# A change to a kernel

A Trainium2 kernel in raw Bass. Each change is traced through the code before it is run; then its result is given, and at the end why.

## The inputs

From the reference program:

~~~python
D_MODEL = 1024
BATCH = 1
SEQ = 256
DEPTH = 2
D_FF = 2816
DN_ALPHA = (2.0 * DEPTH) ** 0.25
DN_BETA = (8.0 * DEPTH) ** -0.25
LN_EPS = 1e-5
N_MOD = 9
RG_WIDTH = D_MODEL
RG_BLOCKS = 16
RG_BLOCK = RG_WIDTH // RG_BLOCKS
CONV_W = 4
RG_C = 8.0
GLA_HEADS = 4
GLA_DK = (D_MODEL // 2) // GLA_HEADS
GLA_DV = D_MODEL // GLA_HEADS
GLA_RANK = 16
GLA_TAU = 16.0
GLA_CHUNK = 64
EVEN_SPLITS = (RG_WIDTH, RG_WIDTH, GLA_HEADS * GLA_DK, GLA_HEADS * GLA_DK,
               GLA_HEADS * GLA_DV, GLA_HEADS * GLA_DV, GLA_RANK)
EVEN_OFFSETS = tuple(int(o) for o in np.cumsum(EVEN_SPLITS)[:-1])
EVEN_IN = sum(EVEN_SPLITS)
EVEN_MIX = RG_WIDTH + GLA_HEADS * GLA_DV
MLA_HEADS = 8
MLA_NOPE = 128
MLA_ROPE = 64
MLA_V = 128
MLA_Q_RANK = 256
MLA_KV_RANK = 128
MLA_QBLOCK = 128
ROPE_THETA = 10000.0
ODD_IN = MLA_Q_RANK + MLA_KV_RANK + MLA_ROPE
N_EVEN = (DEPTH + 1) // 2
N_ODD = DEPTH // 2
F32 = jnp.float32
N_HEADS = 8
KV_HEADS = 2
GROUP = N_HEADS // KV_HEADS
HEAD_DIM = 64
def setup_inputs(seed=0):
    out = dict(first_inputs(seed))
    for name, value in second_inputs(seed + 1).items():
        if name != "x":
            out[name + "_2"] = value
    return out
def setup_inputs(seed=0):
    import zlib
    import numpy as np
    out = dict(_drawn_inputs(seed))
    spreads = {}
    factors = {'mod_b': 5.397,
     'conv_b': 8.0,
     'rg_ba': 8.0,
     'rg_bx': 8.0,
     'gla_wa2': 3.506,
     'gla_ba': 8.0,
     'gla_norm_g': 8.0,
     'q_norm_g': 8.0,
     'kv_norm_g': 8.0,
     'rel_bias_2': 8.0,
     'norm_ffn1_2': 5.476,
     'norm_mix_2': 6.219,
     'q_norm_2': 8.0,
     'k_norm_2': 8.0,
     'sink_2': 8.0,
     'conv_b_2': 12.871,
     'conv_ln_g_2': 19.174,
     'conv_ln_b_2': 26.691,
     'norm_ffn2_2': 6.118,
     'norm_pe_2': 200.0}
    for name, (base, spread) in spreads.items():
        noise = np.random.default_rng([zlib.crc32(name.encode()), seed]).standard_normal(out[name].shape)
        drawn = base * np.exp(spread * noise) if base else spread * noise
        out[name] = __import__('jax').numpy.asarray(drawn.astype(out[name].dtype))
    for name, factor in factors.items():
        out[name] = (out[name] * factor).astype(out[name].dtype)
    return out
~~~

## The kernel

This version passes the check below. Parts that the changes do not touch are left out, as marked.

~~~python
import math
from contextlib import ExitStack
import numpy as np
import concourse.bass as bass
from concourse import mybir
F32 = mybir.dt.float32
F32R = mybir.dt.float32r
I32 = mybir.dt.int32
ALU = mybir.AluOpType
ACT = mybir.ActivationFunctionType
AX_X = mybir.AxisListType.X
P = 128
T = 256
D = 1024
DM = D // P
DFF = 2816
DEPTH = 2
PAIRS = DFF // T
# ... lines 19 to 21 left out
RAW = 4
SPLIT = 2
# ... lines 24 to 28 left out
HEADS_G, DK, DV = 4, 128, 256
CHUNK = 64
# ... lines 31 to 43 left out
NBLK = START + 4 * (FFN_A + FFN_B) + EVEN_A + EVEN_B + ODD_A + ODD_M + ODD_B \
    + 2 * (2 * (FFN_A + FFN_B) + WIN_A + 2 + 2 + 4 + 4 + 1)
WINDOW_AT = [NBLK - 190 + 33, NBLK - 95 + 33]
# ... lines 47 to 51 left out
POOL_FROM, POOL_TO = 6, 18
PARAMS = [("c", 8), ("mod_b", NVEC * 8), ("ln_g", 48), ("ln_b", 48), ("conv_w", 32), ("conv_b", 8),
# ... lines 54 to 61 stand in the diff
for _name, _n in PARAMS:
    AT[_name] = (NPAR, _n)
    NPAR += _n
def build(nc, xT, stream, start, mods, params, wbd, wa2, pT, pos, masks, onehot, rb, toep, outT):
    with ExitStack() as ctx:
# ... lines 67 to 70 left out
        def sem(name):
            return ctx.enter_context(nc.semaphore(name))
# ... lines 73 to 76 left out
        u_hi = sb("u_hi", [P, DM, T], F32R)
        u_lo = sb("u_lo", [P, DM, T], F32R)
        h_hi = sb("h_hi", [P, 2 * PAIRS, T], F32R)
        h_lo = sb("h_lo", [P, 2 * PAIRS, T], F32R)
        sc = sb("sc", [P, 44, T])
# ... lines 82 to 91 left out
        rstd = sb("rstd", [P, 2, T])
# ... lines 93 to 101 left out
        hank = modmem[:, 0:MODRING, :].rearrange("p a n -> p (a n)").rearrange("p (h n) -> p h n", h=8)
# ... lines 103 to 109 stand in the diff
            .rearrange("p (c n) -> p c n", c=4)
        acc = ps("acc", [P, 4, 512])
        ab = ps("ab", [P, 2, 512])
        mb = ps("mb", [P, 2, 512])
        acc8 = acc[:].rearrange("p b (m t) -> p (b m) t", m=2)
        def v2(bank):
            return bank.rearrange("p (m t) -> p m t", m=2)
        raw_ready = [sem(f"raw_ready{i}") for i in range(RAW)]
        hi_ready = sem("hi_ready")
        lo_ready = sem("lo_ready")
        blk_done = sem("blk_done")
        bank_evac = [sem("bank_evac0"), sem("bank_evac1")]
        prod_ready = sem("prod_ready")
        hhi_ready = sem("hhi_ready")
        h_ready = sem("h_ready")
        acc_done = sem("acc_done")
# ... lines 126 to 142 left out
        var_ready = sem("var_ready")
        std_ready = sem("std_ready")
# ... lines 145 to 150 left out
        rinv_ready = sem("rinv_ready")
# ... lines 152 to 158 left out
        dve_chain = sem("dve_chain")
# ... lines 160 to 192 left out
        rvar_ps = sem("rvar_ps")
# ... lines 194 to 208 left out
        olo_ready = sem("olo_ready")
# ... lines 210 to 212 left out
        hank_in = sem("hank_in")
# ... lines 214 to 219 stand in the diff
        cpad_ready = sem("cpad_ready")
# ... lines 221 to 225 left out
        cstd_ready = sem("cstd_ready")
        cn2_ready = sem("cn2_ready")
# ... lines 228 to 230 left out
        sig_ready = sem("sig_ready")
        m1_ready = sem("m1_ready")
        comb_ready = sem("comb_ready")
        combhi_ready = sem("combhi_ready")
        comblo_ready = sem("comblo_ready")
        p_in = sem("p_in")
        phi_ready = sem("phi_ready")
        plo_ready = sem("plo_ready")
        out_done = sem("out_done")
        block = ctx.enter_context(nc.Block())
        def at(n, it, per=RAW):
            return n if it is None else it * per + n
# ... lines 243 to 245 left out
        Z, UF = 0, 8
# ... lines 247 to 263 left out
        def _(pool):
# ... lines 265 to 308 left out
            for h in range(8):
# ... lines 310 to 317 stand in the diff
                    nc.gpsimd.tensor_tensor(gated, gated, r, ALU.mult).then_inc(g2_ready, 1)
                n[0] += PAIRS
            def split_window(l):
                g = WINDOW_AT[l] + POOL_FROM
                pool.wait_ge(lo_ready, g)
                for b in range(g, WINDOW_AT[l] + POOL_TO):
                    pool.wait_ge(hi_ready, b - START + 1)
# ... lines 325 to 333 stand in the diff
            a = [0]
            links = [0]
            ph = [0]
            cnt = {"norm": 0, "var": 0, "uf": 0, "x": 0, "h": 0}
            def link(ins):
                links[0] += 1
                ins.then_inc(act_chain, 1)
                act.wait_ge(act_chain, links[0])
            def split_hi(n, it=None):
                if n >= NBLK:
                    return
                act.wait_ge(raw_ready[n % RAW], at(16 * (n // RAW + 1), it, 16))
                if n - START >= SPLIT:
                    act.wait_ge(blk_done, at(n - START - SPLIT + 1, it))
                nc.scalar.activation(whi[:, n % SPLIT, :], raw[:, n % RAW, :], ACT.Copy).then_inc(hi_ready, 1)
            def done(n, it=None):
                act.wait_ge(blk_done, at(n - START + 1, it))
# ... lines 351 to 356 left out
            def skip():
                a[0] += 1
                split_hi(g[0] + SPLIT)
                g[0] += 1
# ... lines 361 to 369 left out
            def ffn(pair):
                with act.Fori(0, 5) as it:
                    for j in range(2):
                        pair(g[0], j, j, it)
                g[0] += 20
                a[0] += 20
                pair(g[0], 0, 10, None)
                g[0] += 2
                a[0] += 2
                with act.Fori(0, 2) as it:
                    for j in range(RAW):
                        split_hi(g[0] + j + SPLIT, it)
                for j in range(8, FFN_B - 1):
                    split_hi(g[0] + j + SPLIT)
                g[0] += FFN_B
                ph[0] += 1
            def b_blocks(n):
                for i in range(n):
                    if i < n - 1:
                        split_hi(g[0] + SPLIT)
                    g[0] += 1
                ph[0] += 1
# ... lines 392 to 398 left out
            def square_pairs(src, ready, base, n=4):
                for q in range(n):
# ... lines 401 to 410 stand in the diff
                for m in range(DM):
                    if m % 2 == 0:
                        acc_wait(m // 2)
                    nc.scalar.activation(sc[:, Z + m, :], acc8[:, m, :], ACT.Copy, scale=gatec[:, m:m + 1])\
# ... lines 415 to 421 stand in the diff
                    act.wait_ge(n_ready, 4 * n + m // 2 + 1)
                    nc.scalar.activation(sc[:, UF + m, :], sc[:, Z + m, :], ACT.Identity,
                                         bias=bcol[:, m:m + 1], scale=gcol[:, m:m + 1]).then_inc(y_ready, 1)
                for q in range(4):
                    act.wait_ge(y_ready, 16 * n + 8 + 2 * q + 2)
                    nc.scalar.activation(u_hi[:, 2 * q:2 * q + 2, :], sc[:, UF + 2 * q:UF + 2 * q + 2, :],
                                         ACT.Copy).then_inc(uhi_ready, 1)
            def norm2(l, which):
                gc = AT["norms2"][0] + 16 * which + 8 * l
                def lead(q):
                    act.wait_ge(xg_ready, cnt["uf"] + q + 1)
                    nc.scalar.activation(u_hi[:, 2 * q:2 * q + 2, :], sc[:, UF + 2 * q:UF + 2 * q + 2, :],
                                         ACT.Copy).then_inc(uhi_ready, 1)
                for q in range(4):
                    act.wait_ge(x_ready, cnt["x"] + q + 1)
                    for m in (2 * q, 2 * q + 1):
                        ins = nc.scalar.activation(sc[:, UF + m, :], x[:, m, :], ACT.Copy,
                                                   scale=par[:, gc + m:gc + m + 1])
# ... lines 440 to 446 left out
                    catch_up()
# ... lines 448 to 454 stand in the diff
                act.wait_ge(bank_evac[b], at((a[0] + 2 * k) // 2 + 1, it, 2))
                nc.scalar.activation(gated, gated, ACT.Silu).then_inc(silu_ready, 1)
                split_hi(n + 2 * k + 1 + SPLIT, it)
                act.wait_ge(bank_evac[1 - b], at((a[0] + 2 * k + 1) // 2 + 1, it, 2))
                o = bass.ds(at(2 * j, it, 4), 2)
                nc.scalar.activation(h_hi[:, o, :], prod, ACT.Copy).then_inc(hhi_ready, 1)
            def gate_blocks(func, n):
                for i in range(n):
# ... lines 463 to 465 left out
                    nc.scalar.activation(gated, v2(ab[:, b, :]), func).then_inc(bank_evac[b], 1)
# ... lines 467 to 472 left out
            def even():
# ... lines 474 to 520 left out
                nc.scalar.activation(sc[:, 40:44, :].rearrange("p a n -> p (a n)"),
                                     acc[:, 0:2, :].rearrange("p a n -> p (a n)"), ACT.Copy).then_inc(ket_ready, 1)
                for h in range(HEADS_G):
                    act.wait_ge(o_ps, h + 1)
                    nc.scalar.activation(sc[:, 16 + 2 * h:18 + 2 * h, :], v2(mb[:, h % 2, :]), ACT.Copy).then_inc(o_ready, 1)
# ... lines 526 to 532 stand in the diff
                b_blocks(EVEN_B)
            def attend(n, i, scale, sinks):
                causal_ = sinks is None
                if i < 8:
# ... lines 537 to 540 left out
                    for qb in range(2):
                        w = P if causal_ and qb == 0 else T
                        ins = nc.scalar.activation(pb[:, qb, 0:w], mb[:, k % 2, qb * T:qb * T + w], ACT.Exp,
                                                   scale=scale, bias=small[:, s + qb:s + qb + 1],
                                                   accum_out=small[:, s + 2 + qb:s + 3 + qb])
                    if not causal_:
                        ins = nc.scalar.activation(small[:, s + 4:s + 6], small[:, s:s + 2], ACT.Exp,
                                                   bias=col("sink_2", 8 * sinks + i))
# ... lines 549 to 556 left out
                if 2 <= i <= 9:
                    h = i - 2
                    k = n + h
                    if causal_:
                        act.wait_ge(pv_ps, k + 1)
                        nc.scalar.activation(h_hi[:, h, :], acc[:, 2 + k % 2, 0:T], ACT.Copy).then_inc(ohi_ready, 1)
# ... lines 563 to 566 left out
            def odd():
                act.dma_start(posi, pos).then_inc(rope_in, 16)
                act.dma_start(causal, masks[:, 0:512]).then_inc(rope_in, 16)
                evac(ACT.Copy, sc[:, 32:34, :], v2(ab[:, a[0] % 2, :]))
                evac(ACT.Copy, sc[:, 34:36, :], v2(ab[:, a[0] % 2, :]))
                evac(ACT.Copy, sc[:, 36, :], ab[:, a[0] % 2, 0:T])
                act.wait_ge(bank_evac[(a[0] - 1) % 2], (a[0] - 1) // 2 + 1)
# ... lines 574 to 581 stand in the diff
                act.wait_ge(ang_ready, 1)
                nc.scalar.activation(sc[:, 29, :], sc[:, 40, :], ACT.Sin)
                nc.scalar.activation(sc[:, 30, :], sc[:, 41, :], ACT.Sin).then_inc(trig_ready, 1)
                done(g[0])
                nc.scalar.activation(sc[:, 0:8, :], acc8, ACT.Copy).then_inc(up_evac, 1)
# ... lines 587 to 592 left out
                nc.scalar.activation(sc[:, 8:16, :], acc8, ACT.Copy).then_inc(up_evac, 1)
# ... lines 594 to 601 left out
            def window(l):
# ... lines 603 to 610 left out
                nc.scalar.activation(small[:, 8:10], mb[:, 0, 0:2], ACT.Copy).then_inc(rcol_ready, 1)
                act.wait_ge(rcol_ready, l + 1)
                done(g[0])
                for t in range(2):
                    ins = nc.scalar.activation(sc[:, 22, t * P:t * P + P], ab[:, a[0] % 2, t * T:t * T + P], ACT.Copy,
                                               scale=small[:, 8 + t:9 + t])
                ins.then_inc(bank_evac[a[0] % 2], 1)
                tick()
                act.wait_ge(bank_evac[(a[0] - 2) % 2], (a[0] - 2) // 2 + 1)
                nc.scalar.activation(sc[:, 32:38, :], sc[:, 16:22, :], ACT.Square).then_inc(wsq_ready, 1)
                for j in range(12):
                    split_hi(g[0] + SPLIT)
                    if j == 0:
# ... lines 624 to 632 stand in the diff
                    elif j >= 4:
                        act.wait_ge(bank_evac[a[0] % 2], a[0] // 2 + 1)
                        o = 2 * (j - 4)
                        nc.scalar.activation(sc[:, o:o + 2, :], sc[:, o:o + 2, :], ACT.Sigmoid).then_inc(sig_ready, 1)
                    tick()
                    if j >= 1:
                        attend(8 + 8 * l, j - 1, 1.0, l)
# ... lines 640 to 647 stand in the diff
                                               bias=col("conv_ln_b_2", 4 * l + i), scale=col("conv_ln_g_2", 4 * l + i))
# ... lines 649 to 655 stand in the diff
                    act.wait_ge(comb_ready, 4 * l + q + 1)
                    nc.scalar.activation(u_hi[:, 2 * q:2 * q + 2, :], sc[:, 2 * q:2 * q + 2, :], ACT.Copy)\
                        .then_inc(combhi_ready, 1)
                catch_up()
                b_blocks(4)
# ... lines 661 to 672 stand in the diff
                act.dma_start(sc[:, 8 + 8 * k:16 + 8 * k, :].rearrange("p a n -> p (a n)"), start[:, k, :])\
# ... lines 674 to 683 left out
            for m in range(DM):
                ins = nc.scalar.activation(sc[:, UF + m, :], x[:, m, :], ACT.Identity,
                                           bias=bcol[:, m:m + 1], scale=gcol[:, m:m + 1])
# ... lines 687 to 713 left out
        def _(dve):
# ... lines 715 to 719 left out
            def link(ins):
                links[0] += 1
                ins.then_inc(dve_chain, 1)
                dve.wait_ge(dve_chain, links[0])
            def split_lo(n, it=None):
                if n >= NBLK:
                    return
                dve.wait_ge(hi_ready, at(n - START + 1, it))
                nc.vector.tensor_tensor(wlo[:, n % SPLIT, :], raw[:, n % RAW, :],
                                        whi[:, n % SPLIT, :].bitcast(F32), ALU.subtract).then_inc(lo_ready, 1)
            def done(n, it=None):
                dve.wait_ge(blk_done, at(n - START + 1, it))
# ... lines 732 to 736 left out
            def b_blocks(n):
                for i in range(n):
                    if i < n - 1:
                        split_lo(g[0] + SPLIT)
                    g[0] += 1
                ph[0] += 1
# ... lines 743 to 749 left out
            def ffn_pair(n, k, j, it):
                b = (a[0] + 2 * k) % 2
# ... lines 752 to 764 stand in the diff
                nc.vector.tensor_tensor(gated, v2(ab[:, b, :]), rstd[:, 0, :].unsqueeze(1).broadcast_to([P, 2, T]),
                                        ALU.mult).then_inc(bank_evac[b], 1)
# ... lines 767 to 778 stand in the diff
                        pair(g[0], j, j, it)
                g[0] += 20
                a[0] += 20
                cnt["hhi"] += 10
                cnt["g2"] += 10
                pair(g[0], 0, 10, None)
                g[0] += 2
                a[0] += 2
                cnt["hhi"] += 1
                cnt["g2"] += 1
                if pair is ffn_pair:
                    cnt["g2"] = 0
                with dve.Fori(0, 2) as it:
                    for j in range(RAW):
                        split_lo(g[0] + j + SPLIT, it)
                for j in range(8, FFN_B - 1):
                    split_lo(g[0] + j + SPLIT)
                g[0] += FFN_B
                ph[0] += 1
                if mod is not None:
                    mod_cols(mod, 0.5)
# ... lines 800 to 812 left out
            def u_lo_pairs(q):
                cnt["uhi"] += 1
                dve.wait_ge(uhi_ready, cnt["uhi"])
                nc.vector.tensor_tensor(u_lo[:, 2 * q:2 * q + 2, :], sc[:, UF + 2 * q:UF + 2 * q + 2, :],
                                        u_hi[:, 2 * q:2 * q + 2, :].bitcast(F32), ALU.subtract).then_inc(u_ready, 1)
            def inv_std():
                cnt["std"] += 1
                dve.wait_ge(std_ready, cnt["std"])
                link(nc.vector.reciprocal(rstd[:, 0, :], rstd[:, 0, :]))
            def norm1(n):
# ... lines 823 to 827 left out
                mean = mb[:, 0, 0:T].unsqueeze(1).broadcast_to([P, 2, T])
# ... lines 829 to 835 stand in the diff
                r = rstd[:, 0, :].unsqueeze(1).broadcast_to([P, 2, T])
                for q in range(4):
                    zq = sc[:, Z + 2 * q:Z + 2 * q + 2, :]
                    nc.vector.tensor_tensor(zq, zq, r, ALU.mult).then_inc(n_ready, 1)
# ... lines 840 to 850 left out
            def norm2(l, which, scale=None, add=None):
                for q in range(4):
                    if scale is not None:
                        x_update(q, scale, add)
                    if q:
                        u_lo_pairs(q - 1)
# ... lines 857 to 865 stand in the diff
                xq = x[:, 2 * q:2 * q + 2, :]
                if add is None:
                    nc.vector.scalar_tensor_tensor(out=xq, in0=v2(acc[:, q, :]), scalar=scale, in1=xq,
# ... lines 869 to 873 left out
            def scaled_evac(out):
                done(g[0])
                nc.vector.tensor_tensor(out, v2(ab[:, a[0] % 2, :]), rstd[:, 0, :].unsqueeze(1).broadcast_to([P, 2, T]),
                                        ALU.mult).then_inc(bank_evac[a[0] % 2], 1)
# ... lines 878 to 954 left out
                nc.vector.tensor_tensor(s8, s8, col("chunkmask", 0, 128).unsqueeze(1).broadcast_to([P, 8, P]),
                                        ALU.mult).then_inc(sct_ready, 1)
# ... lines 957 to 1024 left out
                link(nc.vector.tensor_scalar(an, an, col("freq"), None, ALU.mult))
# ... lines 1026 to 1052 left out
                link(nc.vector.tensor_scalar(sc[:, 29, :], sc[:, 29, :], col("sign"), None, ALU.mult))
# ... lines 1054 to 1078 left out
            def window(l):
# ... lines 1080 to 1101 left out
                for j in range(12):
# ... lines 1103 to 1108 left out
                    a[0] += 1
# ... lines 1110 to 1116 stand in the diff
                            ins = nc.vector.scalar_tensor_tensor(out=sc[:, 16 + i, :], in0=sc[:, 16 + i, :], scalar=gc,
# ... lines 1118 to 1131 left out
                    if i >= 2:
# ... lines 1133 to 1149 stand in the diff
                    ins = nc.vector.tensor_tensor(sc[:, 2 * q:2 * q + 2, :], v2(acc[:, q, :]), sc[:, 2 * q:2 * q + 2, :],
                                                  ALU.mult)
# ... lines 1152 to 1176 stand in the diff
            for k in range(DM):
# ... lines 1178 to 1181 left out
                for v in range(2):
                    if k < START:
                        src = raw[:, k, D * v:D * v + D]
                    else:
                        at4 = 8 + 8 * (k - START) + 4 * v
                        src = sc[:, at4:at4 + 4, :].rearrange("p a n -> p (a n)")
# ... lines 1188 to 1238 left out
        def _(pe):
# ... lines 1240 to 1286 left out
            def t_block(cols=T):
                n, an = g[0], a[0]
                split_ready(n)
                pe.wait_ge(bank_evac[an % 2], an // 2)
                wh = whi[:, n % SPLIT, :].rearrange("p (k c) -> p k c", k=DM)
                wl = wlo[:, n % SPLIT, :].rearrange("p (k c) -> p k c", k=DM)
                for t in range(2):
                    for k in range(DM):
                        ins = mm3(ab[:, an % 2, t * T:t * T + cols], wh[:, k, 0:cols], wl[:, k, 0:cols],
                                  u_hi[:, k, t * P:t * P + P], u_lo[:, k, t * P:t * P + P], k == 0, k == DM - 1, False)
# ... lines 1297 to 1307 stand in the diff
                                  xh[:, xk, :], xl[:, xk, :], first and k == 0 and m % 2 == 0, last and k == 1)
                    if last and m % 2 and m < DM - 1:
                        ins.then_inc(acc_done, 1)
                ins.then_inc(blk_done, 1)
            def b_static(xh, xl, n, mod=None):
                for i in range(n):
                    if i == n - 1 and mod is not None:
                        mod_use(mod)
                    b_block(g[0], xh, xl, 2 * i, None, i == 0, i == n - 1)
                    g[0] += 1
            def mod_use(n):
                v = 3 if n < 5 else 1
                for i in range(v):
# ... lines 1321 to 1327 stand in the diff
                if behind is not None:
                    behind()
                a_static(1)
                with pe.Fori(0, 5) as it:
                    for j in range(RAW):
                        a_block(g[0] + j, a[0] + j, it)
                g[0] += 20
                a[0] += 20
                pe.wait_ge(h_ready, cnt["h"] + 1)
                b_block(g[0], h_hi, h_lo, 0, None, True)
                with pe.Fori(0, 2) as it:
                    for j in range(RAW):
                        pe.wait_ge(h_ready, at(cnt["h"] + 2 + j, it))
                        b_block(g[0] + 1 + j, h_hi, h_lo, 2 + 2 * j, it)
                g[0] += 9
                for i in (9, 10):
                    if i == FFN_B - 1 and mod is not None:
                        mod_use(mod)
                    pe.wait_ge(h_ready, cnt["h"] + i + 1)
                    b_block(g[0], h_hi, h_lo, 2 * i, None, False, i == FFN_B - 1)
                    g[0] += 1
                cnt["h"] += FFN_B
# ... lines 1350 to 1356 stand in the diff
                sums(sc[:, UF:UF + 8, :], DM, sq_ready, cnt["sq"], mb[:, 1, 0:T], 2, var_ready)
                cnt["sq"] += 4
            def squares():
                sums(sc[:, Z:Z + 8, :], DM, sq_ready, cnt["sq"], mb[:, 1, 0:T], 2, var_ready)
# ... lines 1361 to 1365 left out
            def even():
# ... lines 1367 to 1435 left out
                pe.wait_ge(osq_ready, 1)
# ... lines 1437 to 1443 stand in the diff
                pe.wait_ge(h_ready, cnt["h"])
                b_static(h_hi, h_lo, EVEN_B, 1)
            def attend(n, i, qk, v, sinks):
# ... lines 1447 to 1465 left out
                if 2 <= i <= 9:
# ... lines 1467 to 1476 left out
                    else:
                        if h >= 4:
                            pe.wait_ge(olo_ready, 8 + 4 * sinks + h // 2 - 1)
# ... lines 1480 to 1484 left out
            def odd():
                first_block()
# ... lines 1487 to 1495 stand in the diff
                pe.wait_ge(up_evac, 1)
                b_block(g[0], u_hi, u_lo, 0, None, True, True)
# ... lines 1498 to 1525 left out
            def window(l):
# ... lines 1527 to 1539 left out
                    ins = nc.tensor.matmul(out, col("headones", 0, 128), sc[:, 32 + i, :], start=True, stop=True)
# ... lines 1541 to 1546 left out
                for j in range(1, 12):
                    a_static(1)
                    if j == 1:
                        pe.wait_ge(wqk_ready, 2 + l)
                        pe.wait_ge(hank_in, 128)
# ... lines 1552 to 1570 stand in the diff
                a_static(3)
                pe.wait_ge(plo_ready, l + 1)
                b_static(h_hi, h_lo, 1)
            pe.wait_ge(params_in, 16)
            pe.wait_ge(startsum, 1)
            for v in range(2):
# ... lines 1577 to 1583 stand in the diff
                norm1(3 * l)
# ... lines 1585 to 1614 left out
def lay_out(i):
# ... lines 1616 to 1625 left out
    def ffn(w1, w2):
        for c in range(0, DFF, T):
            blocks.append(down(w1[:, c:c + T]))
            blocks.append(down(w1[:, DFF + c:DFF + c + T]))
        ups(w2)
# ... lines 1631 to 1678 left out
    rows = np.arange(P)
    half = 32
    freqs = (np.float32(10000.0) ** (-np.arange(half, dtype=np.float32) / np.float32(half))).astype(np.float32)
    chunkmask = ((rows[:, None] // CHUNK == rows[None] // CHUNK) & (rows[:, None] <= rows[None])).astype(np.float32)
    tri = np.where(rows[None] <= rows[:, None], 0.0, NEG).astype(np.float32)
    scanmask = np.broadcast_to((np.arange(T) % CHUNK != 0).astype(np.float32), (P, T))
    parts = {
# ... lines 1686 to 1689 left out
        "norms2": np.concatenate([cols(i[k]) for k in ("norm_ffn1_2", "norm_mix_2", "norm_ffn2_2", "norm_pe_2")], 1),
        "q_norm_2": np.concatenate([i["q_norm_2"]] * 2, 1).T, "k_norm_2": np.concatenate([i["k_norm_2"]] * 2, 1).T,
        "sink_2": np.broadcast_to(i["sink_2"].reshape(1, 16), (P, 16)),
# ... lines 1693 to 1701 stand in the diff
    wbd = np.zeros((P, 2, DM, P), np.float32)
# ... lines 1703 to 1726 left out
~~~

## The check

Each version is built for the chip and then run in the instruction-level simulator with its race detector on. The run must end, and the outputs must be finite and agree with the reference within bounds. A version can fail by a data race, a semaphore race, a deadlock, NaN or inf, wrong values, a read of memory that it has not written, or a refusal by the build. The simulator fills memory that was never written with NaN and refuses most reads of bytes that still belong to an earlier tile. The race detector takes semaphore waits and drains, with what follows from them, as order. Queue order serves between TensorE's matmuls and transposes, except in the row-tile case below; on another engine it does not order a compute instruction's write after an earlier compute instruction's read, whatever the distance. It also counts as data races, when nothing orders them, two engines on one PSUM bank and 32-partition quadrant, reads included; two matmuls from different row tiles of one tiling mode into one bank and quadrant; and two Pool instructions in which different Q7 cores both read or both write the same 16 partitions, the cores being counted from each operand's start partition. A wait on an engine's compute instruction covers its earlier compute instructions. Most reads of SBUF or PSUM bytes last written under another tensor's name are refused, padding included.

## Change 1, to the kernel above

~~~diff
--- before.py
+++ after.py
@@ -54,8 +54,8 @@
           ("rg_ba", 8), ("rg_bx", 8), ("rg_lam", 8), ("gla_ba", 4), ("gla_norm_g", 2),
           ("q_norm_g", 2), ("kv_norm_g", 1), ("norms2", 64), ("q_norm_2", 2), ("k_norm_2", 2),
           ("sink_2", 16), ("conv_w_2", 2 * TAPS * 4), ("conv_b_2", 8), ("conv_ln_g_2", 8),
-          ("conv_ln_b_2", 8), ("freq", 1), ("sign", 1), ("eps5", 1), ("eps6", 1), ("one", 1),
-          ("ident", 128), ("flip", 128), ("ones", 128), ("headones", 128), ("chunkmask", 128)]
+          ("conv_ln_b_2", 8), ("freq", 1), ("sign", 1), ("eps5", 1), ("eps6", 1), ("epsc", 1), ("one", 1), ("minushalf", 1),
+          ("ident", 128), ("flip", 128), ("meanones", 128), ("headones", 128), ("chunkmask", 128)]
 X_UPDATES = 4 + 2 * 4 * 4
 AT = {}
 NPAR = 0
@@ -103,7 +103,7 @@
         def col(name, i=0, n=1):
             return par[:, AT[name][0] + i:AT[name][0] + i + n]
         ident = col("ident", 0, 128)
-        ones = col("ones", 0, 128)
+        meanones = col("meanones", 0, 128)
         def turned(k):
             return sc[:, 32 + 2 * (k % 2):34 + 2 * (k % 2), :].rearrange("p a n -> p (a n)")
         cpad = sc[:, 23:28, :].rearrange("p a n -> p (a n)")[:, 0:4 * (T + 2 * PAD)]\
@@ -214,6 +214,8 @@
         oneh_in = sem("oneh_in")
         wsq_ready = sem("wsq_ready")
         wvar_ps = sem("wvar_ps")
+        wvar_sb = sem("wvar_sb")
+        cvar_sb = sem("cvar_sb")
         wstd_ready = sem("wstd_ready")
         wqk_ready = sem("wqk_ready")
         cgate_ready = sem("cgate_ready")
@@ -310,8 +312,13 @@
                 pool.dma_start(hank[:, h, :], bass.AP(toep.tensor, h * 512, [[1, P], [1, 384]]))\
                     .then_inc(hank_in, 16)
             n = [0]
-            def ffn(first):
-                pool.wait_ge(rinv_ready, first)
+            def rinv(i):
+                pool.wait_ge(std_ready, 6 + i + 1)
+                nc.gpsimd.tensor_tensor(rstd[:, 0, :], rstd[:, 0, :], col("minushalf").broadcast_to([P, T]), ALU.pow)\
+                    .then_inc(rinv_ready, 1)
+            def ffn(i):
+                rinv(i)
+                pool.wait_ge(rinv_ready, i + 1)
                 r = rstd[:, 0, :].unsqueeze(1).broadcast_to([P, 2, T])
                 with pool.Fori(0, PAIRS) as it:
                     pool.wait_ge(silu_ready, at(n[0] + 1, it, 1))
@@ -325,9 +332,18 @@
                     nc.gpsimd.tensor_tensor(wlo[:, b % SPLIT, :], raw[:, b % RAW, :],
                                             whi[:, b % SPLIT, :].bitcast(F32), ALU.subtract).then_inc(lo_ready, 1)
             for l in range(DEPTH):
-                ffn(4 * l + 1)
+                ffn(4 * l)
+                rinv(4 * l + 1)
+                pool.wait_ge(wvar_sb, l + 1)
+                nc.gpsimd.tensor_tensor(sc[:, 32:38, :], sc[:, 32:38, :],
+                                        col("minushalf").unsqueeze(1).broadcast_to([P, 6, T]), ALU.pow)\
+                    .then_inc(wstd_ready, 1)
                 split_window(l)
-                ffn(4 * l + 3)
+                pool.wait_ge(cvar_sb, l + 1)
+                nc.gpsimd.tensor_tensor(rstd[:, 1, :], rstd[:, 1, :], col("minushalf").broadcast_to([P, T]), ALU.pow)\
+                    .then_inc(cstd_ready, 1)
+                ffn(4 * l + 2)
+                rinv(4 * l + 3)
         @block.scalar
         def _(act):
             g = [START]
@@ -401,10 +417,10 @@
                     act.wait_ge(ready, base + q + 1)
                     nc.scalar.activation(sc[:, UF + 2 * q:UF + 2 * q + 2, :], src[:, 2 * q:2 * q + 2, :],
                                          ACT.Square).then_inc(sq_ready, 1)
-            def std(scale, eps):
+            def std():
                 cnt["var"] += 1
                 act.wait_ge(var_ready, cnt["var"])
-                nc.scalar.activation(rstd[:, 0, :], mb[:, 1, 0:T], ACT.Sqrt, bias=col(eps), scale=scale)\
+                nc.scalar.activation(rstd[:, 0, :], mb[:, 1, 0:T], ACT.Sqrt, bias=col("eps5"))\
                     .then_inc(std_ready, 1)
             def norm1(n):
                 act.wait_ge(modcol_ready, n + 1)
@@ -415,7 +431,7 @@
                         .then_inc(y_ready, 1)
                 catch_up()
                 square_pairs(sc[:, Z:Z + 8, :], zc_ready, 4 * n)
-                std(1.0 / D, "eps5")
+                std()
                 if n == 5:
                     return
                 for m in range(DM):
@@ -448,7 +464,9 @@
                 for q in range(4):
                     nc.scalar.activation(sc[:, Z + 2 * q:Z + 2 * q + 2, :], x[:, 2 * q:2 * q + 2, :],
                                          ACT.Square).then_inc(sq_ready, 1)
-                std(1.0 / D, "eps6")
+                cnt["var"] += 1
+                act.wait_ge(var_ready, cnt["var"])
+                nc.scalar.activation(rstd[:, 0, :], mb[:, 1, 0:T], ACT.Identity, bias=col("eps6")).then_inc(std_ready, 1)
             def ffn2_pair(n, k, j, it):
                 b = (a[0] + 2 * k) % 2
                 split_hi(n + 2 * k + SPLIT, it)
@@ -526,7 +544,7 @@
                 act.wait_ge(o_ready, HEADS_G)
                 nc.scalar.activation(sc[:, 32:40, :], sc[:, 16:24, :], ACT.Square).then_inc(osq_ready, 1)
                 act.wait_ge(ovar_ps, 1)
-                nc.scalar.activation(sc[:, 8:12, :], acc8[:, 0:4, :], ACT.Sqrt, bias=col("eps5"), scale=1.0 / DV)\
+                nc.scalar.activation(sc[:, 8:12, :], acc8[:, 0:4, :], ACT.Sqrt, bias=col("eps5"), scale=D / DV)\
                     .then_inc(ostd_ready, 1)
                 gate_blocks(ACT.Gelu_apprx_tanh, 4)
                 gate_blocks(ACT.Silu, 4)
@@ -574,8 +592,8 @@
                 act.wait_ge(bank_evac[a[0] % 2], (a[0] - 2) // 2 + 1)
                 nc.scalar.activation(sc[:, 37:40, :], sc[:, 32:35, :], ACT.Square).then_inc(rsq_ready, 1)
                 act.wait_ge(rvar_ps, 1)
-                nc.scalar.activation(rstd[:, 0, :], mb[:, 0, 0:T], ACT.Sqrt, bias=col("eps5"), scale=1.0 / 256)
-                nc.scalar.activation(rstd[:, 1, :], mb[:, 0, T:2 * T], ACT.Sqrt, bias=col("eps5"), scale=1.0 / 128)\
+                nc.scalar.activation(rstd[:, 0, :], mb[:, 0, 0:T], ACT.Sqrt, bias=col("eps5"), scale=D / 256)
+                nc.scalar.activation(rstd[:, 1, :], mb[:, 0, T:2 * T], ACT.Sqrt, bias=col("eps5"), scale=D / 128)\
                     .then_inc(rstd_act, 1)
                 act.wait_ge(cn_ready, 1)
                 nc.scalar.activation(u_hi[:, 0:3, :], sc[:, 37:40, :], ACT.Copy).then_inc(cnhi_ready, 1)
@@ -624,9 +642,9 @@
                         act.wait_ge(wvar_ps, l + 1)
                         for i in range(3):
                             bank = [mb[:, 0, :], mb[:, 1, :], acc[:, 0, :]][i]
-                            ins = nc.scalar.activation(sc[:, 32 + 2 * i:34 + 2 * i, :], v2(bank), ACT.Sqrt,
-                                                       bias=col("eps6"), scale=1.0 / 64)
-                        ins.then_inc(wstd_ready, 1)
+                            ins = nc.scalar.activation(sc[:, 32 + 2 * i:34 + 2 * i, :], v2(bank), ACT.Identity,
+                                                       bias=col("eps6"))
+                        ins.then_inc(wvar_sb, 1)
                     elif j in (1, 3):
                         act.wait_ge(bank_evac[a[0] % 2], a[0] // 2 + 1)
                         nc.scalar.activation(gated, gated, ACT.Sigmoid).then_inc(csig_ready, 1)
@@ -640,8 +658,8 @@
                 act.wait_ge(czc_ready, l + 1)
                 nc.scalar.activation(sc[:, 36:40, :], sc[:, 28:32, :], ACT.Square).then_inc(csq_ready, 1)
                 act.wait_ge(cvar_ps, l + 1)
-                nc.scalar.activation(rstd[:, 1, :], mb[:, 1, 0:T], ACT.Sqrt, bias=col("eps5"), scale=1.0 / 512)\
-                    .then_inc(cstd_ready, 1)
+                nc.scalar.activation(rstd[:, 1, :], mb[:, 1, 0:T], ACT.Identity, bias=col("epsc")).then_inc(cvar_sb, 1)
+                b_blocks(2)
                 act.wait_ge(cn2_ready, l + 1)
                 for i in range(4):
                     ins = nc.scalar.activation(sc[:, 36 + i, :], sc[:, 28 + i, :], ACT.Silu,
@@ -649,7 +667,6 @@
                 ins.then_inc(csilu_ready, 1)
                 act.wait_ge(csilu_ready, l + 1)
                 nc.scalar.activation(h_hi[:, 4:8, :], sc[:, 36:40, :], ACT.Copy).then_inc(chi_ready, 1)
-                b_blocks(2)
                 catch_up()
                 b_blocks(2)
                 for q in range(4):
@@ -661,12 +678,15 @@
             def extra(l):
                 act.dma_start(sc[:, 32:34, :], pT[l]).then_inc(p_in, 16)
                 for i in range(4):
-                    act.wait_ge(bank_evac[a[0] % 2], a[0] // 2 + 1)
+                    b = a[0] % 2
+                    done(g[0])
+                    skip()
+                    act.wait_ge(bank_evac[b], (a[0] - 1) // 2 + 1)
                     o = 2 * i + 16
-                    ins = nc.scalar.activation(sc[:, o:o + 2, :], sc[:, o:o + 2, :], ACT.Sigmoid).then_inc(sig_ready, 1)
-                    skip()
-                act.wait_ge(p_in, 16 * (l + 1))
-                nc.scalar.activation(h_hi[:, 0:2, :], sc[:, 32:34, :], ACT.Copy).then_inc(phi_ready, 1)
+                    nc.scalar.activation(sc[:, o:o + 2, :], sc[:, o:o + 2, :], ACT.Sigmoid).then_inc(sig_ready, 1)
+                    if i == 0:
+                        act.wait_ge(p_in, 16 * (l + 1))
+                        nc.scalar.activation(h_hi[:, 0:2, :], sc[:, 32:34, :], ACT.Copy).then_inc(phi_ready, 1)
                 b_blocks(1)
             act.dma_start(cin[:], params[:, 0:8]).then_inc(c_in, 16)
             for k in range(DM - START):
@@ -752,13 +772,14 @@
                 split_lo(n + 2 * k + SPLIT, it)
                 done(n + 2 * k + 1, it)
                 dve.wait_ge(bank_evac[b], at((a[0] + 2 * k) // 2 + 1, it, 2))
+                dve.wait_ge(h_ready, at(cnt["hhi"] + k, it, 2))
                 nc.vector.tensor_tensor(prod, gated, v2(ab[:, 1 - b, :]), ALU.mult)\
                     .then_inc(bank_evac[1 - b], 1)
+                split_lo(n + 2 * k + 1 + SPLIT, it)
                 dve.wait_ge(hhi_ready, at(cnt["hhi"] + k + 1, it, 2))
                 o = bass.ds(at(2 * j, it, 4), 2)
                 nc.vector.tensor_tensor(h_lo[:, o, :], prod, h_hi[:, o, :].bitcast(F32), ALU.subtract)\
                     .then_inc(h_ready, 1)
-                split_lo(n + 2 * k + 1 + SPLIT, it)
             def ffn2_pair(n, k, j, it):
                 b = (a[0] + 2 * k) % 2
                 done(n + 2 * k, it)
@@ -767,12 +788,13 @@
                 split_lo(n + 2 * k + SPLIT, it)
                 done(n + 2 * k + 1, it)
                 dve.wait_ge(g2_ready, at(cnt["g2"] + k + 1, it, 2))
+                dve.wait_ge(h_ready, at(cnt["hhi"] + k, it, 2))
                 nc.vector.tensor_tensor(prod, gated, v2(ab[:, 1 - b, :]), ALU.mult).then_inc(bank_evac[1 - b], 1)
+                split_lo(n + 2 * k + 1 + SPLIT, it)
                 dve.wait_ge(hhi_ready, at(cnt["hhi"] + k + 1, it, 2))
                 o = bass.ds(at(2 * j, it, 4), 2)
                 nc.vector.tensor_tensor(h_lo[:, o, :], prod, h_hi[:, o, :].bitcast(F32), ALU.subtract)\
                     .then_inc(h_ready, 1)
-                split_lo(n + 2 * k + 1 + SPLIT, it)
             def ffn(pair, mod=None):
                 with dve.Fori(0, 5) as it:
                     for j in range(2):
@@ -829,7 +851,7 @@
                 for q in range(4):
                     zq = sc[:, Z + 2 * q:Z + 2 * q + 2, :]
                     dve.wait_ge(z_ready, 8 * n + 2 * q + 2)
-                    nc.vector.scalar_tensor_tensor(out=zq, in0=mean, scalar=-1.0 / D, in1=zq,
+                    nc.vector.scalar_tensor_tensor(out=zq, in0=mean, scalar=-1.0, in1=zq,
                                                    op0=ALU.mult, op1=ALU.add).then_inc(zc_ready, 1)
                 catch_up()
                 inv_std()
@@ -857,9 +879,6 @@
                 u_lo_pairs(3)
                 if scale is not None:
                     catch_up()
-                cnt["std"] += 1
-                dve.wait_ge(std_ready, cnt["std"])
-                nc.vector.reciprocal(rstd[:, 0, :], rstd[:, 0, :]).then_inc(rinv_ready, 1)
                 dve.wait_ge(rinv_ready, 4 * l + which + 1)
             def x_update(q, scale, add):
                 acc_wait(q)
@@ -1110,7 +1129,6 @@
                     g[0] += 1
                     if j == 0:
                         dve.wait_ge(wstd_ready, l + 1)
-                        link(nc.vector.reciprocal(sc[:, 32:38, :], sc[:, 32:38, :]))
                         link(nc.vector.tensor_scalar(small[:, 0:1], col("q_norm_2", l), 64.0 ** -0.5, None, ALU.mult))
                         for i in range(6):
                             gc = small[:, 0:1] if i < 4 else col("k_norm_2", l)
@@ -1133,17 +1151,17 @@
                         rest(n, i - 2, l)
                 dve.wait_ge(cmean_ps, l + 1)
                 cm = mb[:, 0, 0:T].unsqueeze(1).broadcast_to([P, 4, T])
-                nc.vector.scalar_tensor_tensor(out=sc[:, 28:32, :], in0=cm, scalar=-1.0 / 512, in1=sc[:, 28:32, :],
+                nc.vector.scalar_tensor_tensor(out=sc[:, 28:32, :], in0=cm, scalar=-D / 512, in1=sc[:, 28:32, :],
                                                op0=ALU.mult, op1=ALU.add).then_inc(czc_ready, 1)
                 dve.wait_ge(cstd_ready, l + 1)
-                link(nc.vector.reciprocal(rstd[:, 1, :], rstd[:, 1, :]))
-                nc.vector.tensor_tensor(sc[:, 28:32, :], sc[:, 28:32, :],
-                                        rstd[:, 1, :].unsqueeze(1).broadcast_to([P, 4, T]), ALU.mult).then_inc(cn2_ready, 1)
+                nc.vector.scalar_tensor_tensor(out=sc[:, 28:32, :], in0=sc[:, 28:32, :], scalar=(512 / D) ** 0.5,
+                                               in1=rstd[:, 1, :].unsqueeze(1).broadcast_to([P, 4, T]),
+                                               op0=ALU.mult, op1=ALU.mult).then_inc(cn2_ready, 1)
+                dve.wait_ge(lo_ready, WINDOW_AT[l] + POOL_TO)
+                b_blocks(2)
                 dve.wait_ge(chi_ready, l + 1)
                 nc.vector.tensor_tensor(h_lo[:, 4:8, :], sc[:, 36:40, :], h_hi[:, 4:8, :].bitcast(F32), ALU.subtract)\
                     .then_inc(clo_ready, 1)
-                dve.wait_ge(lo_ready, WINDOW_AT[l] + POOL_TO)
-                b_blocks(2)
                 dve.wait_ge(sig_ready, 12 * l + 8)
                 for q in range(4):
                     acc_wait(q)
@@ -1152,25 +1170,29 @@
                     ins.then_inc(m1_ready, 1)
                 catch_up()
                 b_blocks(2)
+                def comb_lo(q):
+                    dve.wait_ge(combhi_ready, 4 * l + q + 1)
+                    nc.vector.tensor_tensor(u_lo[:, 2 * q:2 * q + 2, :], sc[:, 2 * q:2 * q + 2, :],
+                                            u_hi[:, 2 * q:2 * q + 2, :].bitcast(F32), ALU.subtract).then_inc(comblo_ready, 1)
                 for q in range(4):
                     acc_wait(q)
                     link(nc.vector.tensor_tensor(sc[:, 8 + 2 * q:10 + 2 * q, :], v2(acc[:, q, :]),
                                                  sc[:, 8 + 2 * q:10 + 2 * q, :], ALU.mult))
                     nc.vector.tensor_tensor(sc[:, 2 * q:2 * q + 2, :], sc[:, 2 * q:2 * q + 2, :],
                                             sc[:, 8 + 2 * q:10 + 2 * q, :], ALU.add).then_inc(comb_ready, 1)
-                for q in range(4):
-                    dve.wait_ge(combhi_ready, 4 * l + q + 1)
-                    nc.vector.tensor_tensor(u_lo[:, 2 * q:2 * q + 2, :], sc[:, 2 * q:2 * q + 2, :],
-                                            u_hi[:, 2 * q:2 * q + 2, :].bitcast(F32), ALU.subtract).then_inc(comblo_ready, 1)
+                    if q:
+                        comb_lo(q - 1)
+                comb_lo(3)
                 catch_up()
                 b_blocks(4)
             def extra(l):
                 for i in range(4):
                     scaled_evac(sc[:, 16 + 2 * i:18 + 2 * i, :])
                     step()
-                dve.wait_ge(phi_ready, l + 1)
-                nc.vector.tensor_tensor(h_lo[:, 0:2, :], sc[:, 32:34, :], h_hi[:, 0:2, :].bitcast(F32), ALU.subtract)\
-                    .then_inc(plo_ready, 1)
+                    if i == 0:
+                        dve.wait_ge(phi_ready, l + 1)
+                        nc.vector.tensor_tensor(h_lo[:, 0:2, :], sc[:, 32:34, :], h_hi[:, 0:2, :].bitcast(F32),
+                                                ALU.subtract).then_inc(plo_ready, 1)
                 b_blocks(1)
             nc.vector.memset(rbs[32:33, :], NEG_INF)
             dve.wait_ge(cact_ready, 1)
@@ -1297,11 +1319,13 @@
                 ins.then_inc(blk_done, 1)
                 g[0] += 1
                 a[0] += 1
-            def b_block(n, xh, xl, i, it=None, first=False, last=False):
+            def b_block(n, xh, xl, i, it=None, first=False, last=False, taken=None):
                 split_ready(n, it)
                 wh = whi[:, n % SPLIT, :].rearrange("p (k c) -> p k c", k=2)
                 wl = wlo[:, n % SPLIT, :].rearrange("p (k c) -> p k c", k=2)
                 for m in range(DM):
+                    if taken is not None and m % 2 == 0:
+                        pe.wait_ge(taken[0], taken[1] + m // 2 + 1)
                     for k in range(2):
                         xk = i + k if it is None else bass.ds(it * 8 + (i + k), 1)
                         ins = mm3(acc8[:, m, :], wh[:, k, m * P:m * P + P], wl[:, k, m * P:m * P + P],
@@ -1321,7 +1345,7 @@
                     pe.wait_ge(modacc_ready, 3 * n + i + 1)
                     for m in range(DM):
                         ins = nc.tensor.matmul(mb[:, 1, 8 * i + m:8 * i + m + 1], modacc[:, (3 * n + i) % MODRING, m * P:m * P + P],
-                                               ones[:, 0:1], start=True, stop=True)
+                                               col("one"), start=True, stop=True)
                     ins.then_inc(modps_ready, 1)
             def ffn(mod=None, behind=None):
                 first_block()
@@ -1350,7 +1374,7 @@
             def sums(src, tiles, ready, base, out, per=2, done=None):
                 for m in range(tiles):
                     pe.wait_ge(ready, base + m // per + 1)
-                    ins = nc.tensor.matmul(out, ones, src[:, m, :], start=(m == 0), stop=(m == tiles - 1))
+                    ins = nc.tensor.matmul(out, meanones, src[:, m, :], start=(m == 0), stop=(m == tiles - 1))
                 ins.then_inc(done, 1)
             def norm1(n):
                 sums(sc[:, Z:Z + 8, :], DM, z_ready, 8 * n, mb[:, 0, 0:T], 1, mean_ready)
@@ -1437,7 +1461,7 @@
                 pe.wait_ge(state_ready, HEADS_G)
                 for h in range(HEADS_G):
                     for d in range(2):
-                        ins = nc.tensor.matmul(acc8[:, h, :], ones, sc[:, 32 + 2 * h + d, :], start=(d == 0), stop=(d == 1))
+                        ins = nc.tensor.matmul(acc8[:, h, :], meanones, sc[:, 32 + 2 * h + d, :], start=(d == 0), stop=(d == 1))
                 ins.then_inc(ovar_ps, 1)
                 a_static(8)
                 cnt["h"] += 8
@@ -1487,9 +1511,9 @@
                 a_static(1)
                 a_static(1, (0,))
                 pe.wait_ge(rsq_ready, 1)
-                nc.tensor.matmul(mb[:, 0, 0:T], ones, sc[:, 37, :], start=True, stop=False)
-                nc.tensor.matmul(mb[:, 0, 0:T], ones, sc[:, 38, :], start=False, stop=True)
-                nc.tensor.matmul(mb[:, 0, T:2 * T], ones, sc[:, 39, :], start=True, stop=True).then_inc(rvar_ps, 1)
+                nc.tensor.matmul(mb[:, 0, 0:T], meanones, sc[:, 37, :], start=True, stop=False)
+                nc.tensor.matmul(mb[:, 0, 0:T], meanones, sc[:, 38, :], start=False, stop=True)
+                nc.tensor.matmul(mb[:, 0, T:2 * T], meanones, sc[:, 39, :], start=True, stop=True).then_inc(rvar_ps, 1)
                 pe.wait_ge(cnlo_ready, 1)
                 b_block(g[0], u_hi, u_lo, 0, None, True, True)
                 g[0] += 1
@@ -1552,19 +1576,22 @@
                     attend(8 + 8 * l, j - 1, qk, lambda h, kt: vw[:, kt, 64 * (h // 4):64 * (h // 4) + 64], l)
                 pe.wait_ge(conv_ready, 2 * l + 2)
                 for i in range(4):
-                    ins = nc.tensor.matmul(mb[:, 0, 0:T], ones, sc[:, 28 + i, :], start=(i == 0), stop=(i == 3))
+                    ins = nc.tensor.matmul(mb[:, 0, 0:T], meanones, sc[:, 28 + i, :], start=(i == 0), stop=(i == 3))
                 ins.then_inc(cmean_ps, 1)
+                pe.wait_ge(olo_ready, 8 + 4 * l + 4)
+                b_block(g[0], h_hi, h_lo, 0, None, True)
                 pe.wait_ge(csq_ready, l + 1)
                 for i in range(4):
-                    ins = nc.tensor.matmul(mb[:, 1, 0:T], ones, sc[:, 36 + i, :], start=(i == 0), stop=(i == 3))
+                    ins = nc.tensor.matmul(mb[:, 1, 0:T], meanones, sc[:, 36 + i, :], start=(i == 0), stop=(i == 3))
                 ins.then_inc(cvar_ps, 1)
-                pe.wait_ge(olo_ready, 8 + 4 * l + 4)
-                b_static(h_hi, h_lo, 2)
+                b_block(g[0] + 1, h_hi, h_lo, 2, None, False, True)
                 pe.wait_ge(clo_ready, l + 1)
-                pe.wait_ge(m1_ready, 4 * l + 4)
-                b_static(h_hi[:, 4:8, :], h_lo[:, 4:8, :], 2)
-                pe.wait_ge(comblo_ready, 4 * l + 4)
-                b_static(u_hi, u_lo, 4)
+                b_block(g[0] + 2, h_hi, h_lo, 4, None, True, False, (m1_ready, 4 * l))
+                b_block(g[0] + 3, h_hi, h_lo, 6, None, False, True)
+                for i in range(4):
+                    pe.wait_ge(comblo_ready, 4 * l + i + 1)
+                    b_block(g[0] + 4 + i, u_hi, u_lo, 2 * i, None, i == 0, i == 3, (comb_ready, 4 * l) if i == 0 else None)
+                g[0] += 8
             def extra(l):
                 first_block()
                 squares()
@@ -1577,7 +1604,7 @@
                 for m in range(DM):
                     ins = nc.tensor.matmul(mb[:, 1, 8 * v + m:8 * v + m + 1],
                                            sc[:, 4 * v:4 * v + 4, :].rearrange("p a n -> p (a n)")[:, m * P:m * P + P],
-                                           ones[:, 0:1], start=True, stop=True)
+                                           col("one"), start=True, stop=True)
             ins.then_inc(startacc, 1)
             for l in range(DEPTH):
                 ffn(3 * l)
@@ -1693,9 +1720,9 @@
         "conv_w_2": cols(i["conv_w_2"]), "conv_b_2": cols(i["conv_b_2"]), "conv_ln_g_2": cols(i["conv_ln_g_2"]),
         "conv_ln_b_2": cols(i["conv_ln_b_2"]),
         "freq": freqs[rows % half][:, None], "sign": np.where(rows % 64 < half, -1.0, 1.0)[:, None],
-        "eps5": np.full((P, 1), 1e-5), "eps6": np.full((P, 1), 1e-6), "one": np.ones((P, 1)),
-        "ident": np.eye(P), "flip": np.eye(P)[::-1], "ones": np.ones((P, P)),
-        "headones": (rows[:, None] // 64 == rows[None] // 64), "chunkmask": chunkmask,
+        "eps5": np.full((P, 1), 1e-5), "eps6": np.full((P, 1), 1e-6), "epsc": np.full((P, 1), 512 / D * 1e-5), "minushalf": np.full((P, 1), -0.5),"one": np.ones((P, 1)),
+        "ident": np.eye(P), "flip": np.eye(P)[::-1], "meanones": np.full((P, P), 1.0 / D),
+        "headones": (rows[:, None] // 64 == rows[None] // 64) / 64.0, "chunkmask": chunkmask,
     }
     params = np.concatenate([np.asarray(parts[name], np.float32) for name, _ in PARAMS], 1)
     assert params.shape == (P, NPAR), params.shape
~~~

### Trace

1. Hunks in order.
- Parameters: `epsc`, `minushalf` and `meanones` (1/D) appear, and `headones` is divided by 64.
- Semaphores: `wvar_sb` and `cvar_sb` are new.
- Pool: `rinv(i)`, a pow over `sc[:, 32:38]` and a pow over `rstd[:, 1]`.
- ACT: norm2, wvar and cvar become Identity plus eps. The GLA and MLA scales become D/DV, D/256 and D/128. `b_blocks(2)` moves before the `cn2_ready` wait. `extra` is reordered.
- DVE: `split_lo` moves before `h_lo` with a new `h_ready` wait, reciprocals go, scalars change, `comb_lo` is interleaved.
- PE: `taken` waits in `b_block`, `meanones` and `one` operands, window blocks issued one by one.

2. Arithmetic.
- norm1: the mean PSUM is now sum/1024, with scalar -1.0 and variance plus eps5 unscaled. This matches.
- GLA: sum/1024 times 1024/256 gives sum/256.
- MLA: 1024/256 and 1024/128 give the means over 256 and 128.
- Window q/k: `headones` carries 1/64, and Identity adds eps6.
- Conv LN: the mean scalar -D/512 = -2 restores sum/512. The variance bank holds var/2, epsc is eps/2, and the pow gives sqrt(2)·rstd. The scalar (512/D)**0.5 = 0.7071 cancels the sqrt(2).
- The column sums for mods and start need 1 and not 1/D. They now read `col("one")`, a [P,1] moving operand. The values hold.

3. Who inverts `rstd[:, 0]`, and by which count? `norm1` runs n = 0..5 and calls `std()` before `if n == 5: return`, so six increments come first. norm2 number i gives increment 6+i+1, and `pool.wait_ge(std_ready, 6 + i + 1)` names exactly that. i runs 0,1,2,3 for l=0 and 4..7 for l=1, ending at 14. `rinv_ready` gains one each, and DVE waits `4 * l + which + 1`. Pool's own read in `ffn` has `pool.wait_ge(rinv_ready, i + 1)`, so no Q7 core or pipeline order is assumed. The removed DVE reciprocal took its `cnt["std"]` step with it, and `inv_std` only serves norm1. Every later ACT write of `rstd[:, 0]` comes after the DVE wait on the previous inverse.

4. Is the Pool pow legal? Operands are SBUF fp32: `rstd` and `sc`, with `minushalf` [P,1] broadcast to [P,T] or [P,6,T]. PSUM is not touched, since ACT first moves mb and acc into SBUF. The Trainium skill does not say which ALU ops a GpSimd elementwise instruction accepts. The bases are variances plus eps, hence positive. A residual risk stays on the op itself.

5. Pool order against the window. Pool runs rinv(4l+1), waits `wvar_sb`, then splits window blocks 6..17. ACT reaches the wvar code at j=0 after `split_hi(g[0] + SPLIT)`, block 6 if j=0 is block 4. Could wvar need block 6's lo? PE enters `for j in range(1, 12)` after the headones matmuls, so only blocks up to 4 are ahead of them. DVE splits blocks below 6, so Pool's wait is met. The three Identity writes finish under `ins.then_inc(wvar_sb, 1)` on the last, and a wait on it covers the first two. Pool then writes `sc[:, 32:38]`, and DVE reads after `wstd_ready`. Part of the PE lines is left out.

6. Pool then splits 16 and 17, whose hi parts ACT makes at j=10 and 11, and waits `cvar_sb`. PE issues cmean, then block 16, then waits `csq_ready`. DVE's czc needs only cmean, and ACT's square needs czc, so cvar runs. ACT writes `rstd[:, 1]`, Pool raises it, DVE makes cn2. ACT's `b_blocks(2)` before `cn2_ready` splits only block 18, needing block 16 done. PE issued block 16 before cvar, so no cycle. DVE's lo_ready wait `WINDOW_AT[l] + POOL_TO` needs block 17, which Pool finished before the cvar wait. `split_lo(18)` therefore follows, and the `lo_ready` increments remain ordered.

7. Block 16 now writes acc before `csq_ready`. Are earlier acc readers finished? PE waits `olo_ready` 8+4l+4, after the last attention output's hi and lo, and `conv_ready` 2l+2. The wvar read of `acc[:, 0, :]` precedes `wvar_sb`, hence wstd, wqk and the attention. The exact attention evacuation is left out, but the last lo pair depends on it.

8. `taken` on block g+2: m=0 waits m1 4l+1, m=2 waits 4l+2, m=6 waits 4l+4. DVE increments `m1_ready` inside the q loop after reading `acc[:, q, :]`. Each bank is overwritten only after its read, so PE and DVE hold different banks. The start index 4 then 6 reads h tiles 4,5 and 6,7, the same bytes as the former slice. first/last are True/False and False/True.
 For block g+4, `comb_ready` 4l+m//2+1 follows the linked multiply that read bank q. Blocks g+4+i read u tiles 2i and 2i+1, which `comblo_ready` 4l+i+1 covers. `g[0] += 8` matches 2+2+4.

9. Split availability for those blocks. Block 18 comes from the first `b_blocks(2)`, 19 from `catch_up` after m1, 20 from the second `b_blocks(2)`, 21 from the catch_up after comb. Block 20 needs comblo 4l+1. DVE emits `comb_lo(0)` after comb 1, waiting on ACT's combhi, which needs only comb_ready. Comb 1..3 need acc from blocks 18 and 19. `combhi` also orders the DVE add before the comb_lo read. No cycle appears.

10. FFN pairs. Formerly `split_lo` after `h_lo` let blk_done cover the read of prod, and the move removes that. The replacement is `dve.wait_ge(h_ready, at(cnt["hhi"] + k, it, 2))`.
 First trip: k=0, it=0 waits cnt, the previous total. k=1 waits cnt+1. it=2, k=0 waits cnt+4, with pairs 0..3 done. The last pair has cnt already raised by 10 and waits cnt+10. Each is an increment already issued on DVE, so no hang.
 It requires hhi and h totals to be equal. FFN adds 11 to each. PE adds 8 in even, while the DVE side of even is left out.
 Gated: its rewrite in the next pair follows `hhi_ready`, which ACT posts after `bank_evac[1 - b]` from the prod multiply. ACT makes hi of n+2k+3 before its h_hi copy, so the earlier `split_lo` cannot hang.

11. `extra`. ACT takes b before `skip()` and then waits `(a[0] - 1) // 2 + 1`, the old a. The split before the wait needs block g, covered by `done`. At i=0, h_hi[0:2] is overwritten after `done(g[0])`, so PE has ended ffn2's reads. DVE posts scaled_evac before waiting `phi_ready`, and ACT needs only that evacuation. PE still waits `plo_ready` before reading.

12. Silu writes `sc[:, 36:40]` after `cvar_ps`, so PE's reads of the squares are over. cn2 reads the Pool result after `cstd_ready`. `par` grows by two columns, 8 bytes.

13. Weighing: no fault is found. The riskiest new access is DVE rewriting `prod` after the moved `split_lo`, closed by the `h_ready` wait. Next is PE's early overwrite of acc, closed by `taken`. Open points are the Pool pow operation and the unseen hhi count in even. The forecast is a pass.

Verdict before the run: it passes the check (chance of passing: 82 in 100).

### Result

The version failed with a data race.

~~~text
RaceCondition: Single-core race (core 0)
READ(sc) without proper synchronization with prior op WRITE(sc) which is Activation instruction #1105, but this READ is only synchronized with Activation instructions through #1104.
Prior Instruction I-3032 : ACT Activation wait:S[bank_evac0]>=120 out=[dt.float32@sc_set+5120:[[11264, 128], [1, 512]]] in=[dt.float32@sc_set+5120:[[11264, 128], [1, 512]], 0, 1, 0] func=ActivationFunctionType.Sigmoid  update:S[sig_ready]++1
Current Instruction I-5749 : DVE TensorTensor wait:S[acc_done]>=60 out=[dt.float32@sc_set+5120:[[11264, 128], [1, 512]]] in=[dt.float32@acc_set+1024:[[2048, 128], [1, 512]], dt.float32@sc_set+5120:[[11264, 128], [1, 512]]] op=AluOpType.mult  update:S[dve_chain]++1
~~~

## Trying a fix

The ACT write is the sigmoid with `update:S[sig_ready]`; its offset 5120 is tile 20 of `sc`, so it is the `i == 2` pass of `extra`. The DVE multiply of bank 2 of `acc` by tiles 20 and 21 waits only `acc_done>=60`. Formerly ACT posted `phi_ready` after all four sigmoids, so DVE's wait for it ordered all of them. The change posts it at `i == 0`. Later ordering comes from `split_lo` waits on `hi_ready`, but ACT now splits before each sigmoid, and near `NBLK` the `i == 3` split likely does not exist: coverage stops at #1104. The other `extra` likely gets cover from the following norm. DVE needs a wait on all four sigmoids; `sig_ready` gains 8 in `window` and 4 here, giving `12 * l + 12`. After the loop, both early posts stay.

~~~diff
--- before.py
+++ after.py
@@ -1194,4 +1194,5 @@
                         nc.vector.tensor_tensor(h_lo[:, 0:2, :], sc[:, 32:34, :], h_hi[:, 0:2, :].bitcast(F32),
                                                 ALU.subtract).then_inc(plo_ready, 1)
+                dve.wait_ge(sig_ready, 12 * l + 12)
                 b_blocks(1)
             nc.vector.memset(rbs[32:33, :], NEG_INF)
~~~

The new wait orders every sigmoid of `extra` before the final multiplies, `i == 3` included. DVE has by then posted all four evacuations and splits and `plo_ready`, and ACT's sigmoids need nothing later from DVE, so no cycle arises. The count agrees with the existing `12 * l + 8` in `window`. The remaining risk is a second fault in the left-out closing code or the Pool pow values, which the race stopped short of comparing. Chance of passing: 88 in 100.

The patched version passed the check.

The run confirms that a DVE wait on all four sigmoids clears the race, and that no second fault shows in the simulator; the patched version was not run on a chip. It cures the fault and keeps both early posts. It gives up only DVE running ahead of the last sigmoids before its closing updates. That the other `extra` is covered by the following norm was a guess at left-out lines.

## Why change 1 failed

A wait on an engine's compute instruction covers that instruction and, as the check states, its earlier compute instructions, never later ones. Before the change, DVE's wait on `phi_ready` ordered its final multiplies after every sigmoid, because ACT posted it behind the whole sigmoid loop. PE's wait on `plo_ready` carried the same order and now carries only the early part. The Trainium skill's overview calls unsynchronised access to the same memory by independent engines a real hazard, so a chip could multiply by raw gate values.

The trace in hindsight. Step 11 failed. It looked at `h_hi[0:2]`, the split and `phi_ready`, and closed with "PE still waits `plo_ready` before reading". It never asked who reads `sc[:, 16:24]` after the sigmoids, although `sig_ready` is incremented there and the printed `extra` on DVE has no wait on it. The printed window code does wait, with `sig_ready, 12 * l + 8`, which covers none of that layer's last four increments. Following `skip()` to `if n >= NBLK` at l=1 would have shown that no split follows i=2.

Step 9 names `catch_up` as the source of splits, though its body is not printed. Step 4 left the Pool pow open; the patched version passed with it, so the build takes the op and the values hold in the simulator. Step 13 ranked the wrong access as riskiest.

To carry over. When an increment that came after several accesses is moved ahead of some of them, list every later access that its wait ordered after them, and check that each conflicting one is still ordered, by its own wait or by a chain of other waits. Check the last layer separately, where the block splits that give incidental order run out.
